# A change to a kernel

A Trainium2 kernel in Tile. Each change is traced through the code before it is run; then its result is given, and at the end why.

## The inputs

From the reference program:

~~~python
D_MODEL = 1024
BATCH = 1
SEQ = 512
DEPTH = 2
CHUNK = 64
N_A_LAYERS = max(1, DEPTH // 2)
N_B_LAYERS = DEPTH - N_A_LAYERS
A_HEADS = 16
A_HEAD_DIM = D_MODEL // A_HEADS
A_LEFT_CHUNKS = 8
A_BAND = (A_LEFT_CHUNKS + 1) * CHUNK
A_MAX_REL = 2 * CHUNK
B_HEADS = 16
B_NOPE_DIM = 64
B_ROPE_DIM = 32
B_V_DIM = 64
B_Q_LORA = 384
B_KV_LORA = 256
ROPE_THETA = 10000.0
Q_BLOCK = 128
FFN_DIM = 2816
CONV_WIDTH = 3
NORM_EPS = 1e-6
NEG_INF = -1e30
DEPTH_2 = 1
EPS = 1e-6
DA_HEADS = 8
DA_HEAD_DIM = 64
DA_WIDTH = DA_HEADS * 2 * DA_HEAD_DIM
ML_HEADS = 4
ML_WIDTH = D_MODEL
ML_HEAD_DIM = ML_WIDTH // ML_HEADS
CONV_WIDTH_2 = 4
D_FF = 2816
FFN_RES = 0.5
N_MOD = 9
_drawn_inputs = setup_inputs
def setup_inputs(seed=0):
    out = dict(first_inputs(seed))
    for name, value in second_inputs(seed + 1).items():
        if name != "x":
            out[name + "_2"] = value
    return out
def setup_inputs(seed=0):
    import zlib
    import numpy as np
    out = dict(_drawn_inputs(seed))
    spreads = {}
    factors = {'norm1_g': 8.0,
     'norm2_g': 5.805,
     'kv_mod_b': 8.0,
     'kv_norm_g': 8.0,
     'b_kv_lat_norm_g': 8.0,
     'b_q_norm_g': 8.0,
     'f_conv_b': 6.303,
     'final_g': 2.865,
     'lambda_q1_2': 45.939,
     'lambda_k1_2': 64.0,
     'lambda_q2_2': 14.592,
     'g_subln_2': 50.846,
     'conv_b_2': 8.0,
     'ml_skip_2': 95.714,
     'g_mlnorm_2': 79.021,
     'g_ff2_2': 11.09,
     'g_ff1_2': 5.992}
    for name, (base, spread) in spreads.items():
        noise = np.random.default_rng([zlib.crc32(name.encode()), seed]).standard_normal(out[name].shape)
        drawn = base * np.exp(spread * noise) if base else spread * noise
        out[name] = __import__('jax').numpy.asarray(drawn.astype(out[name].dtype))
    for name, factor in factors.items():
        out[name] = (out[name] * factor).astype(out[name].dtype)
    return out
~~~

## The kernel

This version passes the check below. Parts that the changes do not touch are left out, as marked.

~~~python
import math
from contextlib import ExitStack
import numpy as np
import concourse.bass as bass
import concourse.tile as tile
from concourse import mybir
from concourse.masks import make_identity
from concourse._compat import with_exitstack
F32 = mybir.dt.float32
F32R = mybir.dt.float32r
I32 = mybir.dt.int32
AF = mybir.ActivationFunctionType
ALU = mybir.AluOpType
PSUM = bass.MemoryType.PSUM
T = 512
P = 128
D = 1024
KD = 8
FF = 2816
KF = 22
CH = 64
NCH = T // CH
EPS = 1e-6
NEG = -1e30
BIG = 3.0e38
PARTS = [(0, 8), (8, 16), (16, 20)]
TAIL = 2
_COLS = [
# ... lines 29 to 36 left out
_OFF = {}
# ... lines 38 to 41 left out
NPAR = _n
def _blocks(w):
    k, n = w.shape
    return np.ascontiguousarray(
        w.reshape(k // P, P, n // P, P).transpose(2, 1, 0, 3).reshape(n // P, P, k)
    )
def _group(b, g):
    n, p, k = b.shape
    return np.ascontiguousarray(b.reshape(n // g, g, p, k).transpose(0, 2, 1, 3).reshape(n // g, p, g * k))
def _slab(w, cols, kts):
    k, n = w.shape
    a = w.reshape(k // P // kts, kts, P, n // cols, cols).transpose(3, 0, 2, 1, 4)
    return np.ascontiguousarray(a.reshape(n // cols, k // P // kts, P, kts * cols))
def _tail(w):
    return _group(_blocks(w[-TAIL * P:]), 4)
def _rows(w, k0, k1, g):
    return _group(_blocks(w[k0 * P:k1 * P]), g)
def _down(o, name, w):
    o[name + "0"] = _rows(w, 0, 8, 1)
    o[name + "1"] = _rows(w, 8, 16, 1)
    o[name + "2"] = _rows(w, 16, 20, 2)
    o[name + "t"] = _tail(w)
def _consts():
# ... lines 65 to 78 left out
    scanm = np.ascontiguousarray(np.stack([
        np.tile(np.where(first, 0.0, 1.0), (4, 1)), np.tile(np.where(first, NEG, 0.0), (4, 1)),
# ... lines 81 to 83 left out
    pl = np.zeros((4, 7, P), np.float32)
# ... lines 85 to 98 left out
def layout(i):
# ... lines 100 to 130 left out
    o["wkr"] = _blocks(np.tile(i["b_wkr"], (1, 4)))
# ... lines 132 to 159 left out
FULL = slice(0, T)
HALVES = (slice(0, T // 2), slice(T // 2, T))
class _Norm:
    def __init__(self, k, gs, sh):
        self.k, self.gs, self.sh = k, gs, sh
        self.accs = [k.tmp(tag="acc", bufs=3) for _ in range(2)]
        self.r, self.t = k.norm_tmps()
        self.u = [k.hl(k.gp, "u", 16) for _ in range(KD)]
    def stat(self, j, cs, fast=False):
        k = self.k
        if fast:
            ins = k.sq(self.accs[1], j, k.h[j], cs, first=j == 0)
        else:
            ins = k.sq(self.accs[j // 4], j, k.h[j], cs, eng=None if j // 4 else k.nc.gpsimd, first=j % 4 == 0)
        if j == 0 and cs.start == 0:
            k.lnexp(ins)
    def sums(self, cs):
        return self.k.colsum([(a, self.k.ones) for a in self.accs], cs)
    def apply(self, cs):
        k = self.k
        k.rsqrt(self.r, self.sums(cs), D, cs, self.t)
        self.write(cs)
    def write(self, cs):
        for j in range(KD):
            self.one(j, self.gs, cs)
    def one(self, j, gs, cs):
        k = self.k
        k.norm_mod(k.h[j], self.r, gs[:, j:j + 1], self.sh[:, j:j + 1], *self.u[j], cs,
                   k.nc.gpsimd if j % 2 else k.nc.vector)
class _Norm2(_Norm):
    def __init__(self, k, g, gs, sh):
        super().__init__(k, gs, sh)
        self.g = g
        self.gg = k.gp.tile([P, 8], F32, tag="gs", bufs=3, name="gg")
        k.nc.vector.tensor_tensor(self.gg, g, gs, ALU.mult)
        self.accs2 = [self.accs.pop(), k.tmp(tag="acc", bufs=3)]
        self.r1 = k.tmp(tag="rr", bufs=2)
    def stat(self, j, cs):
        k = self.k
        ins = k.sq(self.accs[0], j, k.h[j], cs, first=j == 0)
        if j == 0 and cs.start == 0:
            k.lnexp(ins)
        k.sq(self.accs2[j // 4], j, k.h[j], cs, self.g[:, j:j + 1], eng=None if j // 4 else k.nc.gpsimd,
             first=j % 4 == 0)
    def apply(self, cs):
        k, nc = self.k, self.k.nc
        ps = k.colsum([(a, k.epsones) for a in self.accs] + [(a, k.ones) for a in self.accs2], cs)
        k.rsqrt(self.r, ps, D, cs, self.t, eps=(k.eps2, EPS * EPS))
        for j in range(KD):
            self.one(j, self.gg, cs)
    def finish(self):
        k, nc = self.k, self.k.nc
        for cs in HALVES:
            k.rsqrt(self.r1, self.sums(cs), D, cs, self.t)
        for j in range(KD):
            h = k.h[j]
            nc.vector.scalar_tensor_tensor(h, h, self.g[:, j:j + 1], self.r1, ALU.mult, ALU.mult)
class _NormOut(_Norm):
    def __init__(self, k, g):
        self.k, self.g = k, g
        self.accs = [k.tmp(tag="acc", bufs=3) for _ in range(2)]
        self.r, self.t = k.norm_tmps()
    def write(self, cs):
        k, nc = self.k, self.k.nc
        for j in range(KD):
            h = k.h[j][:, cs]
            nc.vector.scalar_tensor_tensor(h, h, self.g[:, j:j + 1], self.r[:, cs], ALU.mult, ALU.mult)
            nc.sync.dma_start(k.out[j][:, cs], h)
class _K:
    def __init__(self, ctx, tc, a, out, dbg=None):
        self.tc, self.nc, self.a, self.out = tc, tc.nc, a, out
        self.dbg = dbg
        pool = lambda name, **k: ctx.enter_context(tc.tile_pool(name=name, bufs=1, **k))
        self.gp = pool("gp")
        self.ps = pool("ps", space=PSUM)
        self.dp = pool("dp", space=bass.MemoryType.DRAM)
        self.bg = []
    def col(self, name, j=0, n=1):
        return self.par[:, _OFF[name] + j: _OFF[name] + j + n]
    def tmp(self, shape=(P, T), dt=F32, tag="tmp", bufs=6):
        return self.gp.tile(list(shape), dt, tag=tag, bufs=bufs, name=tag)
    def pg(self, n=T, tag="g"):
        return self.ps.tile([P, n], F32, tag=tag, bufs={"g": 3, "s": 2, "t": 2, "o": 1}[tag], name="ps_" + tag)
    def wload(self, ap, n=1024):
        nc = self.nc
        r = self.gp.tile([P, 1024], F32, tag="wr", bufs=4, name="wr")
        nc.sync.dma_start(r[:, :n], ap)
        h = self.gp.tile([P, 1024], F32R, tag="wh", bufs=3, name="wh")
        l = self.gp.tile([P, 1024], F32R, tag="wl", bufs=3, name="wl")
        nc.scalar.copy(h[:, :n], r[:, :n])
        nc.vector.tensor_tensor(l[:, :n], r[:, :n], h[:, :n].bitcast(F32), ALU.subtract)
        return h, l
    def mm3(self, ps, wh, wl, xh, xl, start, stop):
        mm = self.nc.tensor.matmul
        mm(ps, wh, xh, start=start, stop=False)
        mm(ps, wh, xl, start=False, stop=False)
        mm(ps, wl, xh, start=False, stop=stop)
    def gemm(self, w, acts, off=0, tag="g"):
        ps = self.pg(tag=tag)
        n = len(acts)
        for k, (xh, xl) in enumerate(acts):
            s = slice(off + k * P, off + k * P + P)
            self.mm3(ps, w[0][:, s], w[1][:, s], xh, xl, k == 0, k == n - 1)
        return ps
    def split(self, src, h, l):
        self.nc.scalar.copy(h, src)
        self.nc.vector.tensor_tensor(l, src, h.bitcast(F32), ALU.subtract)
    def hl(self, pool, tag, bufs, src=None):
        h = pool.tile([P, T], F32R, tag=tag, bufs=bufs, name=tag + "h")
        l = pool.tile([P, T], F32R, tag=tag, bufs=bufs, name=tag + "l")
        if src is not None:
            self.split(src, h, l)
        return h, l
    def run_bg(self, n):
        for _ in range(min(n, len(self.bg))):
            self.bg.pop(0)()
    def sq(self, acc, j, src, cs=FULL, scale=1.0, eng=None, first=False):
        nc = self.nc
        if first:
            return nc.scalar.activation(acc[:, cs], src[:, cs], AF.Square, scale=scale)
        s = self.tmp(tag="sq", bufs=2)
        ins = nc.scalar.activation(s[:, cs], src[:, cs], AF.Square, scale=scale)
        (eng or nc.vector).tensor_tensor(acc[:, cs], acc[:, cs], s[:, cs], ALU.add)
        return ins
    def colsum(self, accs, cs=FULL, tag="s"):
        ps = self.pg(tag=tag)[:, :cs.stop - cs.start]
        for n, (acc, w) in enumerate(accs):
            self.nc.tensor.matmul(ps, w, acc[:, cs], start=n == 0, stop=n == len(accs) - 1)
        return ps
    def lnexp(self, ins):
        with self.tc.issue_after(ins.ins):
            self.preload = self.nc.scalar.preload_act_table_set("natural_log_exp_and_others")
    def rsqrt(self, r, ms, dim, cs, tmp, eps=None):
        nc = self.nc
        r, t = r[:, cs], tmp[:, cs]
        with self.tc.issue_after(self.preload.ins):
            nc.scalar.activation(r, ms, AF.Ln, bias=eps[0] if eps else self.eps, scale=1.0 / dim)
            nc.scalar.activation(r, r, AF.Exp, scale=-0.5)
        nc.vector.scalar_tensor_tensor(t, r, -0.5 / dim, r, ALU.mult, ALU.mult)
        nc.vector.scalar_tensor_tensor(t, ms, (eps[1] if eps else EPS) * dim, t, ALU.add, ALU.mult)
        nc.vector.scalar_tensor_tensor(r, t, 1.5, r, ALU.add, ALU.mult)
    def norm_tmps(self):
        return self.tmp(tag="rr", bufs=2), self.tmp(tag="nt", bufs=1)
    def norm_mod(self, src, r, gs, sh, h, l, cs=FULL, eng=None):
        nc = self.nc
        eng = eng or nc.vector
        t = self.tmp(tag="tn", bufs=2)[:, cs]
        nc.vector.scalar_tensor_tensor(t, src[:, cs], gs, r[:, cs], ALU.mult, ALU.mult)
# ... lines 308 to 330 left out
    def tail_weights(self, pool, tag, wname):
        nc = self.nc
        w = pool.tile([P, 4, 1024], F32R, tag=tag, name="tw")
        for q in range(2):
            r = self.gp.tile([P, 1024], F32, tag="wr", bufs=4, name="wr")
            nc.sync.dma_start(r, self.a[wname][q])
            self.split(r, w[:, q], w[:, 2 + q])
        return w
    def tail(self, tw, acts, gate, norm):
        for cs in HALVES:
            for j in range(8):
                ps = self.pg(tag="gsgtgstg"[j])[:, :T // 2]
                q, off = j // 4, (j % 4) * TAIL * P
                for k in range(TAIL):
                    s = slice(off + k * P, off + k * P + P)
                    self.mm3(ps, tw[:, q, s], tw[:, 2 + q, s], acts[k][0][:, cs], acts[k][1][:, cs],
                             k == 0, k == TAIL - 1)
                self.resid(j, ps, gate[:, j:j + 1], cs)
                norm.stat(j, cs)
            norm.apply(cs)
    def resid(self, j, ps, g, cs=FULL):
        self.nc.vector.scalar_tensor_tensor(self.h[j][:, cs], ps, g, self.h[j][:, cs], ALU.mult, ALU.add)
    def gemm_halves(self, ws, acts):
        pss = [self.pg() for _ in ws]
        for cs in HALVES:
            for w, ps in zip(ws, pss):
                for k, (xh, xl) in enumerate(acts):
                    s = slice(k * P, k * P + P)
                    self.mm3(ps[:, cs], w[0][:, s], w[1][:, s], xh[:, cs], xl[:, cs], k == 0, k == len(acts) - 1)
        return pss
    def gemv(self, j, cact, bias):
        nc = self.nc
        w = self.gp.tile([P, D], F32, tag="wr", bufs=4, name="wr")
        nc.sync.dma_start(w, self.a["mod"][j])
        nc.vector.tensor_tensor_reduce(w, w, cact, 1.0, 0.0, ALU.mult, ALU.add, accum_out=self.mods[:, j:j + 1])
        nc.vector.tensor_tensor(self.mods[:, j:j + 1], self.mods[:, j:j + 1], bias, ALU.add)
    def gain_scale(self, sc, g):
        nc = self.nc
        o = self.gp.tile([P, 8], F32, tag="gs", bufs=3, name="gs")
        nc.vector.scalar_tensor_tensor(o, sc, 1.0, g, ALU.add, ALU.mult)
        return o
    def softmax(self, pool, s, n, add, scale, pn):
        nc = self.nc
        st = self.gp.tile([P, 4], F32, tag="st", bufs=12, name="st")
        p = pool.tile([P, T], F32, tag="p", bufs=pn, name="p")
        nc.vector.tensor_tensor_reduce(p[:, :n], s[:, :n], add, -scale, BIG, ALU.add, ALU.min, accum_out=st[:, 0:1])
        nc.scalar.activation(p[:, :n], p[:, :n], AF.Exp, bias=st[:, 0:1], scale=-1.0, accum_out=st[:, 1:2])
        nc.vector.reciprocal(st[:, 2:3], st[:, 1:2])
        return p, st
    def head(self, pool, probs, v, m):
        nc = self.nc
        pth = pool.tile([P, 13, P], F32R, tag="pth", bufs=2, name="pth")
        ptl = pool.tile([P, 13, P], F32R, tag="ptl", bufs=2, name="ptl")
        for i in range(4):
            p = probs(i)
            t = self.pg(tag="t")
            for j in range(i + 1):
                nc.tensor.transpose(t[:, j * P:(j + 1) * P], p[:, j * P:(j + 1) * P], self.ident)
            sl = slice(i, 4 * i + 1, 3)
            self.split(t[:, :P * (i + 1)].rearrange("p (j q) -> p j q", q=P), pth[:, sl, :], ptl[:, sl, :])
        ps = self.pg(tag="o")
        o = ps[:m, :]
        for j in range(4):
# ... lines 394 to 396 left out
    def vsplit(self, pool, src):
        h = pool.tile([P, 4, P], F32R, tag="vs", bufs=4, name="vsh")
        l = pool.tile([P, 4, P], F32R, tag="vs", bufs=4, name="vsl")
        self.split(src, h, l)
        return h, l
    def pair_out(self, pool, dram, p, ps, e):
        if e == 0:
            self.o32 = pool.tile([P, T], F32, tag="o", bufs=2, name="o")
        self.nc.scalar.copy(self.o32[64 * e:64 * e + 64], ps[0:64, :])
        if e == 1 and p < 7:
            self.nc.sync.dma_start(dram[p], self.o32)
    def pairs_back(self, dram):
        oo = []
        for p in range(8):
            if p < 7:
                t = self.tmp(tag="tn", bufs=2)
                self.nc.sync.dma_start(t, dram[p])
            else:
                t = self.o32
            oo.append(self.hl(self.gp, "u", 16, t))
        return oo
    def build(self):
        nc, a, gp = self.nc, self.a, self.gp
        self.ones = gp.tile([P, P], F32, tag="ones", name="ones")
        nc.gpsimd.memset(self.ones, 1.0)
        self.onesr = gp.tile([P, P], F32R, tag="onesr", name="onesr")
        nc.vector.tensor_copy(self.onesr, self.ones)
        self.ident = gp.tile([P, P], F32, tag="ident", name="ident")
        make_identity(nc, self.ident)
        self.eps = gp.tile([P, 1], F32, tag="eps", name="eps")
        nc.gpsimd.memset(self.eps, EPS)
        self.eps2 = gp.tile([P, 1], F32, tag="eps2", name="eps2")
        nc.gpsimd.memset(self.eps2, EPS * EPS)
        self.epsones = gp.tile([P, P], F32, tag="epsones", name="epsones")
        nc.gpsimd.memset(self.epsones, EPS)
        self.par = gp.tile([P, NPAR], F32, tag="par", name="par")
        self.mods = gp.tile([P, 184], F32, tag="mods", name="mods")
        self.mask = gp.tile([P, T], F32, tag="mask", name="mask")
        nc.gpsimd.memset(self.mask, 0.0)
        nc.gpsimd.memset(self.mask[0:64, 448:512], NEG)
        self.h = [gp.tile([P, T], F32, tag=f"h{k}", name=f"h{k}") for k in range(KD)]
        with self.tc.tile_pool(name="ca", bufs=1) as ca:
            cact = self.c_act(ca, 0)
            nc.sync.dma_start(self.par[:, :56], a["par"][:, :56])
            for k in range(KD):
                nc.sync.dma_start(self.h[k][:, HALVES[0]], a["x"][k][:, HALVES[0]])
            m0, m1 = (lambda j: self.mods[:, 8 * j:8 * j + 8]), (lambda j: self.mods[:, 48 + 8 * j:56 + 8 * j])
            mk, ada = (lambda j: self.mods[:, 96 + 8 * j:104 + 8 * j]), (lambda j: self.mods[:, 112 + 8 * j:120 + 8 * j])
            norm = self.block_a(cact, m0)
            jobs = [(j, 0, "mod_b0") for j in range(40, 48)] + [(j, 96, "kv_mod_b") for j in range(96, 112)] + \
                   [(j, 48, "mod_b1") for j in range(48, 96)]
            self.bg = self.gemv_jobs(cact, jobs)
            with self.tc.tile_pool(name="pr", bufs=1) as pr:
                self.rope_tables(pr)
                norm = self.conv_ffn(0, norm, m0(5), 4, lambda: self.norm_of("kv_norm_g", mk(1), mk(0)))
                cact = self.c_act(ca, 1)
                norm = self.mla(norm, m1)
            self.bg = self.gemv_jobs(cact, [(j, 112, "b_ada") for j in range(112, 184)])
            norm = self.conv_ffn(1, norm, m1(5), 4, lambda: _Norm2(
                self, self.col("final_g", 0, 8), self.gain_scale(ada(1), self.col("g_ff1", 0, 8)), ada(0)))
        norm = self.swiglu("1", norm, ada(2), lambda: self.norm_of("g_mix", ada(4), ada(3)))
        norm = self.mix(norm, ada)
        self.swiglu("2", norm, ada(8), lambda: _NormOut(self, self.col("g_final", 0, 8)))
    def c_act(self, ca, j):
        nc = self.nc
        row = self.gp.tile([P, 1024], F32, tag="wr", bufs=4, name="crow")[0:1]
        nc.sync.dma_start(row, self.a["c"][j:j + 1, :])
        nc.scalar.activation(row, row, AF.Silu)
        c = ca.tile([P, D], F32, tag="cact", name="cact")
        for q in range(2):
            s = slice(q * 512, q * 512 + 512)
            ps = self.pg()
            nc.tensor.matmul(ps, self.ones[0:1, :], row[:, s], start=True, stop=True)
            nc.scalar.copy(c[:, s], ps)
        return c
    def gemv_jobs(self, cact, jobs):
        return [lambda j=j, j0=j0, b=b: self.gemv(j, cact, self.col(b, j - j0)) for j, j0, b in jobs]
    def norm_of(self, g, sc, sh):
        return _Norm(self, self.gain_scale(sc, self.col(g, 0, 8)), sh)
    def dump(self, name, tiles):
        if self.dbg and name in self.dbg:
            for k, t in enumerate(tiles):
                self.nc.sync.dma_start(self.dbg[name][k], t)
    def block_a(self, cact, m0):
        nc, a, gp = self.nc, self.a, self.gp
        gs = gp.tile([P, 8], F32, tag="gs", bufs=3, name="gs")
        norm = _Norm(self, gs, m0(0))
        u = norm.u
        with self.tc.tile_pool(name="pa", bufs=1) as pa:
            v32 = pa.tile([P, 4, 1024], F32, tag="v32", name="v32")
            def modulation(k):
                for j in (8 + k, k):
                    self.gemv(j, cact, self.col("mod_b0", j))
                nc.vector.scalar_tensor_tensor(gs[:, k:k + 1], self.mods[:, 8 + k:9 + k], 1.0,
                                               self.col("norm1_g0", k), ALU.add, ALU.mult)
            for cs in HALVES:
                for k in range(KD):
                    if cs.start:
                        nc.sync.dma_start(self.h[k][:, cs], a["x"][k][:, cs])
                    norm.stat(k, cs, fast=True)
                self.rsqrt(norm.r, self.colsum([(norm.accs[1], self.ones)], cs), D, cs, norm.t)
                if not cs.start:
                    modulation(0)
                    w = self.wload(a["wv"][0])
            nc.sync.dma_start(self.par[:, 56:], a["par"][:, 56:])
            banks = [self.pg(tag=c) for c in "gggsstto"]
            vps = [banks[2 * t:2 * t + 2] for t in range(4)]
            for k in range(KD):
                if k:
                    modulation(k)
                    w = self.wload(a["wv"][k])
                h, l = u[k]
                for q, cs in enumerate(HALVES):
                    norm.one(k, gs, cs)
                    for t in (2 * q, 2 * q + 1):
                        ts = slice(t * P, t * P + P)
                        for c in range(2):
                            ns = slice(c * 512, c * 512 + 512)
                            self.mm3(vps[t][c], h[:, ts], l[:, ts], w[0][:, ns], w[1][:, ns], k == 0, k == KD - 1)
            for t in range(4):
                for c in range(2):
                    cs = slice(c * 512, c * 512 + 512)
                    nc.scalar.copy(v32[:, t, cs], vps[t][c])
            self.bg = self.gemv_jobs(cact, [(j, 0, "mod_b0") for j in range(16, 40)])
            od = [self.dp.tile([P, T], F32, tag=f"oa{p}", name=f"oa{p}") for p in range(7)]
            for p in range(8):
                wq = self.wload(a["wqk"][2 * p])
                ps = self.gemm(wq, u)
                qh, ql = self.hl(pa, "q", 4)
                nc.scalar.activation(qh, ps, AF.Copy, scale=0.125)
                nc.vector.scalar_tensor_tensor(ql, ps, 0.125, qh.bitcast(F32), ALU.mult, ALU.subtract)
                wk = self.wload(a["wqk"][2 * p + 1])
                ps = self.gemm(wk, u)
                kh, kl = self.hl(pa, "k", 4, ps)
                v = self.vsplit(pa, v32[:, :, p * P:p * P + P])
                for e in range(2):
                    b = pa.tile([P, T], F32, tag="b", bufs=2, name="b")
                    nc.sync.dma_start(b, a["bias"][2 * p + e])
                    nc.gpsimd.memset(b[0:64, 448:512], NEG)
                    rs = slice(64 * e, 64 * e + 64)
                    def probs(i):
                        n = P * (i + 1)
                        s = self.pg(tag="s")
                        qs = slice(i * P, i * P + P)
                        self.mm3(s[:, :n], qh[rs, qs], ql[rs, qs], kh[rs, :n], kl[rs, :n], True, True)
                        pr, st = self.softmax(pa, s, n, b[:, 384 - P * i:512], 1.0, 4)
                        nc.vector.tensor_scalar(pr[:, :n], pr[:, :n], st[:, 2:3], None, ALU.mult)
                        return pr
                    self.pair_out(pa, od, p, self.head(pa, probs, [x[:, :, rs] for x in v], 64), e)
                self.run_bg(3)
            out = self.branch_out(pa, od, "wo", m0(2), lambda: self.norm_of("norm2_g0", m0(4), m0(3)))
        self.dump("ha", self.h)
        return out
    def branch_out(self, pool, od, w, gate, mk_norm):
        tw = self.tail_weights(pool, "v32", w + "t")
        oo = self.pairs_back(od)
        for j in range(8):
            x = self.wload(self.a[w][j], 768)
            self.resid(j, self.gemm(x, oo[:6]), gate[:, j:j + 1])
        norm = mk_norm()
        self.tail(tw, oo[6:], gate, norm)
        return norm
    def conv_ffn(self, l, norm, gate, nbg, mk_norm):
        nc, a, gp = self.nc, self.a, self.gp
        u = norm.u
        cw = lambda tap, j: self.col(f"cw{l}", 44 * tap + j)
        def hidden(pf, f, hid):
            ws = [self.wload(a[f"fin{l}"][f + KF * half]) for half in range(2)]
            pss = self.gemm_halves(ws, u) if f == 0 else None
            y = []
            for half in range(2):
                j = f + KF * half
                ps = pss[half] if pss else self.gemm(ws[half], u)
                t = pf.tile([P, T], F32, tag="cv", bufs=6, name="cv")
                nc.scalar.activation(t, ps, AF.Identity, bias=self.col(f"cb{l}", j), scale=cw(2, j))
# ... lines 572 to 581 left out
    def ffn(self, hidden, wd, gate, mk_norm):
        with self.tc.tile_pool(name="pf", bufs=1) as pf:
            for pi, (f0, f1) in enumerate(PARTS):
# ... lines 585 to 593 left out
                for j in range(8):
                    if j % g == 0:
                        w = self.wload(self.a[f"{wd}{pi}"][j // g])
                    self.resid(j, self.gemm(w, hid, (j % g) * n * P), gate[:, j:j + 1])
            self.run_bg(1000)
            norm = mk_norm()
            self.tail(tw, last, gate, norm)
        return norm
    def rope(self, pool, ps, cos, sin, h, l):
        nc = self.nc
        s = pool.tile([P, T], F32, tag="rt", bufs=2, name="rt")
        nc.vector.stream_shuffle(s, ps, [(j + 16) % 32 for j in range(32)])
        t = pool.tile([P, T], F32, tag="rt", bufs=2, name="rt")
        nc.vector.tensor_tensor(t, ps, cos, ALU.mult)
        nc.vector.tensor_tensor(s, s, sin, ALU.mult)
        nc.vector.tensor_tensor(t, t, s, ALU.add)
        self.split(t, h, l)
    def rope_tables(self, pr):
        nc, a = self.nc, self.a
        hpi = pr.tile([P, 1], F32, tag="hpi", name="hpi")
        nc.gpsimd.memset(hpi, math.pi / 2)
        sgn = pr.tile([P, 1], F32, tag="sgn", name="sgn")
# ... lines 616 to 619 left out
        self.cos = pr.tile([P, T], F32, tag="cos", name="cos")
        self.sin = pr.tile([P, T], F32, tag="sin", name="sin")
        with self.tc.tile_pool(name="pq", bufs=1) as pool:
            pi32 = pool.tile([P, T], I32, tag="pos", name="pos")
            nc.sync.dma_start(pi32, a["pos"].to_broadcast([P, T]))
            ang = pool.tile([P, T], F32, tag="ang", name="ang")
            nc.vector.tensor_copy(ang, pi32)
            nc.vector.tensor_scalar(ang, ang, self.col("inv_freq"), None, ALU.mult)
            n = pool.tile([P, T], F32, tag="n", name="n")
# ... lines 629 to 642 left out
    def mla(self, norm, m1):
        nc, a, gp = self.nc, self.a, self.gp
        with self.tc.tile_pool(name="pm", bufs=1) as pm:
# ... lines 646 to 649 left out
            for ps in self.gemm_halves(ws, u):
                t = pm.tile([P, T], F32, tag="k", bufs=4, name="lat")
                nc.scalar.copy(t, ps)
                ck32.append(t)
            w = self.wload(a["wkr"][0])
            psk = self.gemm(w, u)
            gs1 = self.gain_scale(m1(1), self.col("norm1_g1", 0, 8))
            u1 = [self.hl(gp, "u", 16) for _ in range(KD)]
# ... lines 658 to 661 left out
            for j in range(3):
                w = self.wload(a["wdq"][j])
                t = pm.tile([P, T], F32, tag="q", bufs=4, name="lat")
                nc.scalar.copy(t, self.gemm(w, u1))
                cq32.append(t)
            ck = self.latent_norm(ck32, 256, "lat_g")
            v32 = pm.tile([P, 4, 1024], F32, tag="v32", name="v32")
            for c in range(2):
                w = self.wload(a["wuv"][c])
                for t in range(4):
                    ts = slice(t * P, t * P + P)
                    ps = self.pg()
                    for k in range(2):
                        ks = slice(k * 512, k * 512 + 512)
                        self.mm3(ps, ck[k][0][:, ts], ck[k][1][:, ts], w[0][:, ks], w[1][:, ks], k == 0, k == 1)
                    cs = slice(c * 512, c * 512 + 512)
                    nc.scalar.copy(v32[:, t, cs], ps)
            cq = self.latent_norm(cq32, 384, "q_norm_g")
            scale = (64 + 32) ** -0.5
            od = [self.dp.tile([P, T], F32, tag=f"ob{p}", name=f"ob{p}") for p in range(7)]
            for p in range(8):
# ... lines 683 to 685 left out
                if p % 2 == 0:
                    wuq = self.wload(a["wuq"][p // 2], 768)
                    qr = self.hl(gp, "u", 16)
                    self.rope(pm, self.gemm(wqr, cq, 384 * ((p // 2) % 2)), cos, sin, *qr)
                kn = self.hl(pm, "k", 4, self.gemm(wuk, ck, 256 * (p % 4)))
                qn = self.hl(pm, "q", 4, self.gemm(wuq, cq, 384 * (p % 2)))
                v = self.vsplit(pm, v32[:, :, p * P:p * P + P])
                for e in range(2):
# ... lines 694 to 696 left out
                    def probs(i):
                        n = P * (i + 1)
                        s = self.pg(tag="s")
                        qs = slice(i * P, i * P + P)
                        self.mm3(s[:, :n], qn[0][rs, qs], qn[1][rs, qs], kn[0][rs, :n], kn[1][rs, :n], True, False)
                        self.mm3(s[:, :n], qr[0][rr, qs], qr[1][rr, qs], kr[0][rr, :n], kr[1][rr, :n], False, True)
                        pr, st = self.softmax(pm, s, n, self.mask[:, 384 - P * i:512], scale, 4)
                        nc.vector.tensor_scalar(pr[:, :n], pr[:, :n], st[:, 2:3], None, ALU.mult)
                        return pr
# ... lines 706 to 709 left out
    def swiglu(self, n, norm, gt, mk_norm):
        nc, a, gp = self.nc, self.a, self.gp
        u = norm.u
        hg = gp.tile([P, 8], F32, tag="hg", bufs=2, name="hg")
        nc.vector.tensor_scalar(hg, gt, 0.5, None, ALU.mult)
        def hidden(pf, f, hid):
            if f == 1 and isinstance(norm, _Norm2):
                norm.finish()
            ws = [self.wload(a[f"w{n}{c}"][f]) for c in "gu"]
            pss = self.gemm_halves(ws, u) if f == 0 else [self.gemm(w, u) for w in ws]
            t = pf.tile([P, T], F32, tag="cv", bufs=4, name="cv")
            nc.scalar.activation(t, pss[0], AF.Silu)
            nc.vector.tensor_tensor(t, pss[1], t, ALU.mult)
            hid.append(self.hl(pf, "hid", 24, t))
# ... lines 724 to 726 left out
    def mix(self, norm, ada):
        nc, a, gp = self.nc, self.a, self.gp
        u = norm.u
        with self.tc.tile_pool(name="px", bufs=1) as px:
            mg = self.diff(u, px)
            self.mlstm(u, mg)
            with self.tc.tile_pool(name="pt", bufs=1) as pt:
# ... lines 734 to 736 left out
                for j in range(8):
                    w = self.wload(a["wout"][j], 768)
                    self.resid(j, self.gemm(w, mm[:6]), gt[:, j:j + 1])
                norm = self.norm_of("g_ff2", ada(7), ada(6))
                self.tail(tw, mm[6:], gt, norm)
        self.dump("hx", self.h)
        return norm
    def mlstm(self, u, mg):
        nc, a, gp = self.nc, self.a, self.gp
        dram = {n: [self.dp.tile([P, T], F32, tag=f"{n}{j}", name=f"{n}{j}") for j in range(8)]
                for n in ("mv", "xc", "xs", "so", "sg", "y")}
        for n in ("mq", "mk"):
            dram[n] = [self.dp.tile([4, P, T], F32, tag=f"{n}{h}", name=f"{n}{h}") for h in range(4)]
        with self.tc.tile_pool(name="pl", bufs=1) as pl:
            plc = pl.tile([4, 7 * P], F32, tag="plc", name="plc")
            nc.sync.dma_start(plc, a["pl"])
            tri = pl.tile([P, P], F32, tag="tri", name="tri")
            nc.sync.dma_start(tri, a["tri"])
            slr = [pl.tile([P, T], F32, tag="slr", bufs=2, name="slr") for _ in range(2)]
            for q in range(2):
                nc.sync.dma_start(slr[q], a["slr"][q])
            brow = pl.tile([4, T], F32, tag="brow", name="brow")
            self.ml_prep(pl, u, dram, plc, slr, brow)
            self.ml_heads(pl, u, mg, dram, plc, tri, slr, brow)
    def ml_prep(self, pp, u, dram, plc, slr, b):
        nc, a = self.nc, self.a
        wr = self.gp.tile([P, 1024], F32, tag="wr", bufs=4, name="wif32")
# ... lines 764 to 767 left out
        wif = pp.tile([P, 24, 40], F32R, tag="wifr", name="wifr")
        nc.scalar.copy(wif, wif32)
        nc.vector.tensor_tensor(wif[:, :, 32:40], wif32[:, :, 32:40], wif[:, :, 0:8].bitcast(F32), ALU.subtract)
        big = lambda: pp.tile([P, T], F32, tag="stg", bufs=5, name="stg")
        gps = self.pg(tag="s")
        def conv(j):
            w = self.wload(a["wxm"][j])
            ps = self.gemm(w, u, tag="t")
            x = pp.tile([P, 4, T], F32R, tag="xs", bufs=4, name="xs")
            self.split(ps, x[:, 0], x[:, 1])
# ... lines 778 to 786 left out
        def project(h, xs):
            for ni, n in enumerate("vqk"):
                w = self.wload(a[f"wm{n}"][h], 512)
                for e in range(2):
                    ps = self.gemm(w, [x[n != "v"] for x in xs], 256 * e)
                    if n == "v":
                        t = big()
                        nc.scalar.copy(t, ps)
                        nc.sync.dma_start(dram["mv"][2 * h + e], t)
                        x = self.hl(pp, "qk", 6, t)
# ... lines 797 to 810 left out
        for j in range(8):
# ... lines 812 to 814 left out
            t = big()
            nc.scalar.activation(t, self.gemm(w, u), AF.Sigmoid)
            nc.sync.dma_start(dram["so"][j], t)
            x = big()
# ... lines 819 to 821 left out
    def ml_gates(self, pp, gps, plc, slr, b):
        nc, a = self.nc, self.a
        rows = [x[0:8, q] for x in [pp.tile([P, 4, T], F32, tag="xs", bufs=4, name="rows") for _ in range(2)]
                for q in range(4)]
        row = lambda name: rows.pop()
        gl = row("gl_")
        nc.scalar.copy(gl, gps[32:40, :])
        gt = row("gt")
        nc.vector.scalar_tensor_tensor(gt, gps[0:8, :], self.col("b_if")[0:8], gl, ALU.add, ALU.add)
# ... lines 831 to 846 left out
        sml = pp.tile([4, 32], F32, tag="sml", name="sml")
# ... lines 848 to 856 left out
        def spread():
            psd = self.pg(tag="t")
            nc.tensor.matmul(psd[:, 0:8], plc[:, 2 * P:3 * P], sml[:, 8:16], start=True, stop=True)
            dz = pp.tile([P, 24], F32, tag="dz", name="dz")
# ... lines 861 to 863 left out
            nc.vector.tensor_tensor_scan(dz[:, 17:24], dz[:, 8:15], dz[:, 0:7], 0.0, ALU.mult, ALU.add)
            ps = self.pg(tag="s")
            nc.tensor.matmul(ps, plc[:, 0:P], ig, start=True, stop=True)
            nc.vector.tensor_tensor(slr[0], ps, slr[0], ALU.add)
            ps = self.pg(tag="s")
            nc.tensor.matmul(ps, plc[:, P:2 * P], cm, start=True, stop=True)
            nc.vector.tensor_tensor(slr[1], ps, slr[1], ALU.add)
            nc.vector.tensor_tensor(c3(slr[1]), c3(slr[1]), dz[:, 16:24].unsqueeze(2).to_broadcast([P, 8, CH]), ALU.add)
        return spread
    def ml_heads(self, pl, u, mg, dram, plc, tri, slr, b):
        nc, a, gp = self.nc, self.a, self.gp
        def back(n, j):
            t = pl.tile([P, T], F32, tag="stg", bufs=5, name=n)
            nc.sync.dma_start(t, dram[n][j])
            return t
        def back4(n, h):
            t = pl.tile([P, 4, T], F32R, tag="xs", bufs=4, name=n)
            nc.gpsimd.dma_start(t, dram[n][h].rearrange("b p t -> p b t"))
            return [(t[:, e], t[:, 2 + e]) for e in range(2)]
        tiny = pl.tile([P, 1], F32, tag="tiny", name="tiny")
        nc.gpsimd.memset(tiny, 1e-36)
        lneps = pl.tile([P, 1], F32, tag="lneps", name="lneps")
        nc.gpsimd.memset(lneps, math.log(2 * EPS))
        def scores(h):
            ksl, qsl = back4("mk", h), back4("mq", h)
            x = pl.tile([P, 4, T], F32R, tag="xs", bufs=4, name="sw").rearrange("p a t -> p (a t)")
            x2 = pl.tile([P, T], F32R, tag="qk", bufs=6, name="sw2")
            sw = [(x[:, 0:512], x[:, 512:1024]), (x[:, 1024:1408], x[:, 1408:1792]),
                  (x2[:, 0:256], x2[:, 256:512]), (x[:, 1792:1920], x[:, 1920:2048])]
            hr = slice(32 * h, 32 * h + 10)
            for j in range(4):
                n = T - P * j
                js = slice(P * j, P * j + P)
                s = self.pg(tag="s")
                for e in range(2):
                    self.mm3(s[:, :n], ksl[e][0][:, js], ksl[e][1][:, js], qsl[e][0][:, P * j:], qsl[e][1][:, P * j:],
                             e == 0, e == 1)
                ar = self.pg(tag="t")
                nc.tensor.matmul(ar[:, :n], slr[0][hr, js], slr[1][hr, P * j:], start=True, stop=True)
                nc.vector.tensor_tensor(ar[:, :P], ar[:, :P], tri, ALU.add)
                wt = pl.tile([P, T], F32, tag="wt", bufs=2, name="wt")
                nc.scalar.activation(wt[:, :n], ar[:, :n], AF.Exp)
                nc.vector.scalar_tensor_tensor(wt[:, :n], s[:, :n], 1.0 / 16.0, wt[:, :n], ALU.mult, ALU.mult)
                self.split(wt[:, :n], *sw[j])
            return sw
        def values(h):
            v32 = [back("mv", 2 * h + e) for e in range(2)]
            vt = []
            for tp in range(2):
                ps = self.pg(tag="s")
                for t2 in range(2):
                    for e in range(2):
                        t = 2 * tp + t2
                        nc.tensor.transpose(ps[:, 256 * t2 + P * e:256 * t2 + P * e + P],
                                            v32[e][:, t * P:t * P + P], self.ident)
                vt.append(self.hl(pl, "qk", 6, ps))
            return vt
        def output(h, sw, vt):
            num = []
            for e in range(2):
                ps = self.pg()
                for j in range(4):
                    vs = slice(256 * (j % 2) + P * e, 256 * (j % 2) + P * e + P)
                    self.mm3(ps[:, P * j:], vt[j // 2][0][:, vs], vt[j // 2][1][:, vs], *sw[j], j == 0, j == 3)
                num.append(ps)
            den = self.pg(tag="o")
            for j in range(4):
                for q in range(2):
                    nc.tensor.matmul(den[:, P * j:], self.onesr, sw[j][q], start=j + q == 0, stop=j + q == 4)
            return num, den
        def normed(h, num, den):
            em = self.pg()
            nc.tensor.matmul(em, plc[:, (3 + h) * P:(4 + h) * P], b, start=True, stop=True)
            et = pl.tile([P, T], F32, tag="dt", bufs=1, name="et")
            ins = nc.scalar.activation(et, em, AF.Exp, bias=lneps, scale=2.0)
            if h == 0:
                self.lnexp(ins)
            acc = self.tmp(tag="acc", bufs=3)
            nc.scalar.activation(acc, den, AF.Square, scale=math.sqrt(2 * EPS))
            nc.vector.tensor_tensor(acc, acc, et, ALU.max)
            for e in range(2):
                self.sq(acc, e, num[e])
            r, t = self.norm_tmps()
            self.rsqrt(r, self.colsum([(acc, self.ones)], tag="o"), 256, FULL, t, eps=(tiny, 1e-36))
            y = []
            for e in range(2):
                j = 2 * h + e
                so, xs = back("so", j), back("xs", j)
                t = self.tmp(tag="tn", bufs=2)
                nc.vector.scalar_tensor_tensor(t, num[e], self.col("g_mlnorm", j), r, ALU.mult, ALU.mult)
                nc.vector.tensor_tensor(t, t, so, ALU.mult)
                nc.vector.tensor_tensor(t, t, xs, ALU.add)
                if h < 3:
                    nc.sync.dma_start(dram["y"][j], t)
                y.append(t)
            return y
        def gate(j):
            w = self.wload(a["wgb"][j])
            t = pl.tile([P, T], F32, tag="stg", bufs=5, name="sg")
            nc.scalar.copy(t, self.gemm(w, u))
            nc.sync.dma_start(dram["sg"][j], t)
        sw, vt = scores(0), values(0)
        for h in range(4):
            gate(2 * h)
            nxt = scores(h + 1) if h < 3 else None
            gate(2 * h + 1)
            o = output(h, sw, vt)
            if h < 3:
                vt = values(h + 1)
            y = normed(h, *o)
            sw = nxt
        ybs = [self.hl(gp, "u", 16, back("y", j)) for j in range(6)] + [self.hl(gp, "u", 16, t) for t in y]
        for js in ((0, 1, 2), (3, 4, 5), (6, 7)):
            ws = [self.wload(a["wpb"][j]) for j in js]
            pss = [self.pg() for _ in js]
            for ks in ((0, 6), (6, 8)):
                for w, ps in zip(ws, pss):
                    for k in range(*ks):
                        s = slice(k * P, k * P + P)
                        self.mm3(ps, w[0][:, s], w[1][:, s], *ybs[k], k == 0, k == 7)
            for j, ps in zip(js, pss):
                t = back("sg", j)
                nc.scalar.activation(t, t, AF.Sigmoid)
                nc.vector.tensor_tensor(t, ps, t, ALU.mult)
                nc.vector.tensor_tensor(mg[j], mg[j], t, ALU.add)
    def diff(self, u, px):
        nc, a, gp = self.nc, self.a, self.gp
        ya = []
        y32 = [px.tile([P, T], F32, tag="mg", bufs=8, name="y") for _ in range(8)]
        with self.tc.tile_pool(name="pd", bufs=1) as pd:
            cos = pd.tile([P, T], F32, tag="cos", name="cos")
            sin = pd.tile([P, T], F32, tag="sin", name="sin")
            nc.sync.dma_start(cos, a["ropec"][0])
            nc.sync.dma_start(sin, a["ropec"][1])
            lv = pd.tile([P, 4, 64], F32, tag="lv", name="lv")
            for j in range(4):
                nc.sync.dma_start(lv[:, j], a["lam"][j:j + 1, :].to_broadcast([P, 64]))
            lc = pd.tile([P, 4], F32, tag="lc", name="lc")
            for j in range(2):
                nc.vector.tensor_tensor_reduce(lv[:, 2 * j], lv[:, 2 * j], lv[:, 2 * j + 1], 1.0, 0.0, ALU.mult,
                                               ALU.add, accum_out=lc[:, j:j + 1])
            nc.scalar.activation(lc[:, 0:2], lc[:, 0:2], AF.Exp)
            nc.vector.tensor_tensor(lc[:, 2:3], lc[:, 1:2], lc[:, 0:1], ALU.subtract)
            nc.vector.tensor_scalar(lc[:, 2:3], lc[:, 2:3], -0.2, None, ALU.add)
            gsub = pd.tile([P, 1], F32, tag="gsub", name="gsub")
            nc.vector.tensor_scalar(gsub, self.col("g_subln"), 0.8, None, ALU.mult)
            for hd in range(8):
                if hd % 2 == 0:
                    ws = [self.wload(a["dv"][hd // 2, kk]) for kk in range(2)]
                    v32 = pd.tile([P, 4, 256], F32, tag="v32", bufs=1, name="v32")
                    for t in range(4):
                        ts = slice(t * P, t * P + P)
                        ps = self.pg()[:, :256]
                        for k in range(KD):
                            w, ks = ws[k // 4], slice((k % 4) * 256, (k % 4) * 256 + 256)
                            self.mm3(ps, u[k][0][:, ts], u[k][1][:, ts], w[0][:, ks], w[1][:, ks], k == 0, k == 7)
                        nc.scalar.copy(v32[:, t], ps)
                v = self.vsplit(pd, v32[:, :, (hd % 2) * P:(hd % 2) * P + P])
                qk = []
                for q in range(2):
                    w = self.wload(a["dqk"][2 * hd + q])
                    x = self.hl(pd, "qk", 6)
                    self.rope(pd, self.gemm(w, u), cos, sin, *x)
                    qk.append(x)
                (qh, ql), (kh, kl) = qk
                def probs(i):
                    n = P * (i + 1)
                    qs = slice(i * P, i * P + P)
                    pp = []
                    for c in range(2):
                        rs = slice(64 * c, 64 * c + 64)
                        s = self.pg(tag="s")
                        self.mm3(s[:, :n], qh[rs, qs], ql[rs, qs], kh[rs, :n], kl[rs, :n], True, True)
                        pp.append(self.softmax(pd, s, n, self.mask[:, 384 - P * i:512], 0.125, 4))
                    (p0, s0), (p1, s1) = pp
                    nc.vector.tensor_scalar(p0[:, :n], p0[:, :n], s0[:, 2:3], None, ALU.mult)
                    nc.vector.tensor_tensor(s1[:, 3:4], s1[:, 2:3], lc[:, 2:3], ALU.mult)
                    nc.vector.scalar_tensor_tensor(p0[:, :n], p1[:, :n], s1[:, 3:4], p0[:, :n], ALU.mult, ALU.add)
                    return p0
                ops = self.head(pd, probs, v, P)
                nc.scalar.copy(y32[hd], ops)
                sq = pd.tile([P, T], F32, tag="hn", bufs=2, name="hs")
                nc.scalar.activation(sq, ops, AF.Square)
                r = pd.tile([P, T], F32, tag="hn", bufs=2, name="hr")
                self.rsqrt(r, self.colsum([(sq, self.ones)], tag="o"), 128, FULL, sq)
                nc.vector.scalar_tensor_tensor(y32[hd], y32[hd], gsub, r, ALU.mult, ALU.mult)
            ga = [self.gemm(self.wload(a["wga"][j]), u) for j in range(2)]
            slots = [("qk", 6)] * 6 + [("vs", 4)] * 4 + [("p", 4)] * 4 + [("rt", 2)] * 2
            yas = []
            for j, y in enumerate(y32):
                h, l = [pd.tile([P, T], F32R, tag=t, bufs=n, name="yh") for t, n in slots[2 * j:2 * j + 2]]
# ... lines 1055 to 1057 left out
            for j in range(8):
                t = pd.tile([P, T], F32, tag="hn", bufs=2, name="sg")
                nc.scalar.activation(t, ga.pop(0), AF.Sigmoid)
                m = px.tile([P, T], F32, tag="mg", bufs=8, name="mg")
                nc.vector.tensor_tensor(m, self.gemm(self.wload(a["wpa"][j]), yas), t, ALU.mult)
                mg.append(m)
                if j < 6:
                    ga.append(self.gemm(self.wload(a["wga"][j + 2]), u))
        return mg
@with_exitstack
def body(ctx, tc, a, out, dbg=None):
    _K(ctx, tc, a, out, dbg).build()
def kernel(**inputs):
# ... lines 1071 to 1074 left out
    aps = {
        n: nc.dram_tensor(n, v.shape, mybir.dt.from_np(v.dtype), kind="ExternalInput").ap()
        for n, v in arrays.items()
    }
    out = nc.dram_tensor("out_0_dram", (KD, P, T), F32, kind="ExternalOutput").ap()
# ... lines 1080 to 1085 left out
~~~

## The check

Each version is built for the chip and then run in the instruction-level simulator with its race detector on. The run must end, and the outputs must be finite and agree with the reference within bounds. A version can fail by a data race, a semaphore race, a deadlock, NaN or inf, wrong values, a read of memory that it has not written, or a refusal by the build. The simulator fills memory that was never written with NaN and refuses most reads of bytes that still belong to an earlier tile. Tile gives a tile its slot at its first write; tiles of one tag take their slots in the order in which the code first writes them, while other ready work may be reordered; a deadlock over slots is found when the kernel is built. The race detector takes semaphore waits and drains, with what follows from them, as order. Queue order serves between TensorE's matmuls and transposes, except in the row-tile case below; on another engine it does not order a compute instruction's write after an earlier compute instruction's read, whatever the distance. It also counts as data races, when nothing orders them, two engines on one PSUM bank and 32-partition quadrant, reads included; two matmuls from different row tiles of one tiling mode into one bank and quadrant; and two Pool instructions in which different Q7 cores both read or both write the same 16 partitions, the cores being counted from each operand's start partition. A wait on an engine's compute instruction covers its earlier compute instructions. Most reads of SBUF or PSUM bytes last written under another tensor's name are refused, padding included.

## Change 1, to the kernel above

~~~diff
--- before.py
+++ after.py
@@ -239,7 +239,7 @@
     def tmp(self, shape=(P, T), dt=F32, tag="tmp", bufs=6):
         return self.gp.tile(list(shape), dt, tag=tag, bufs=bufs, name=tag)
     def pg(self, n=T, tag="g"):
-        return self.ps.tile([P, n], F32, tag=tag, bufs={"g": 3, "s": 2, "t": 2, "o": 1}[tag], name="ps_" + tag)
+        return self.ps.tile([P, n], F32, tag=tag, bufs={"g": 2, "s": 3, "t": 2, "o": 1}[tag], name="ps_" + tag)
     def wload(self, ap, n=1024):
         nc = self.nc
         r = self.gp.tile([P, 1024], F32, tag="wr", bufs=4, name="wr")
@@ -499,7 +499,7 @@
                     modulation(0)
                     w = self.wload(a["wv"][0])
             nc.sync.dma_start(self.par[:, 56:], a["par"][:, 56:])
-            banks = [self.pg(tag=c) for c in "gggsstto"]
+            banks = [self.pg(tag=c) for c in "ggssstto"]
             vps = [banks[2 * t:2 * t + 2] for t in range(4)]
             for k in range(KD):
                 if k:
@@ -932,7 +932,7 @@
                     nc.tensor.matmul(den[:, P * j:], self.onesr, sw[j][q], start=j + q == 0, stop=j + q == 4)
             return num, den
         def normed(h, num, den):
-            em = self.pg()
+            em = self.pg(tag="t")
             nc.tensor.matmul(em, plc[:, (3 + h) * P:(4 + h) * P], b, start=True, stop=True)
             et = pl.tile([P, T], F32, tag="dt", bufs=1, name="et")
             ins = nc.scalar.activation(et, em, AF.Exp, bias=lneps, scale=2.0)
@@ -960,7 +960,7 @@
         def gate(j):
             w = self.wload(a["wgb"][j])
             t = pl.tile([P, T], F32, tag="stg", bufs=5, name="sg")
-            nc.scalar.copy(t, self.gemm(w, u))
+            nc.scalar.copy(t, self.gemm(w, u, tag="t"))
             nc.sync.dma_start(dram["sg"][j], t)
         sw, vt = scores(0), values(0)
         for h in range(4):
@@ -973,7 +973,7 @@
             y = normed(h, *o)
             sw = nxt
         ybs = [self.hl(gp, "u", 16, back("y", j)) for j in range(6)] + [self.hl(gp, "u", 16, t) for t in y]
-        for js in ((0, 1, 2), (3, 4, 5), (6, 7)):
+        for js in ((0, 1), (2, 3), (4, 5), (6, 7)):
             ws = [self.wload(a["wpb"][j]) for j in js]
             pss = [self.pg() for _ in js]
             for ks in ((0, 6), (6, 8)):
~~~

### Trace

**1. Hunks.**
- `pg`: "g" goes from 3 to 2 banks, "s" from 2 to 3, with "t" 2 and "o" 1 unchanged.
- `block_a`: the tag string `"gggsstto"` becomes `"ggssstto"`, in eight [P,512] tiles.
- `normed`: `em` moves from "g" to "t".
- `gate`: its `gemm` moves from "g" to "t".
- Output of `ml_heads`: `js` triples become pairs, changing lengths of `ws` and `pss`.

**2. Space.** Each tile is 512 fp32 = 2 KiB, one bank. 2+3+2+1 = 8, and the Trainium skill's PSUM page gives 8 banks per partition. The total fits exactly, as 3+2+2+1 did.

**3. `banks`.** The string has g×2, s×3, t×2, o×1, equal to the new bufs. `vps` pairs are t=0: g,g; t=1: s,s; t=2: s,t; t=3: t,o. Could the third "s" wait for ever on the two `colsum` tiles written earlier? Those are read by `self.rsqrt(norm.r, ...)` for both halves, and neither read depends on `vps`. At k=0 the order of first writes is g g s s s t t o, the list's order. At k=1..7, `modulation(k)` and `wload` take no PSUM. At k=7 `stop` is set, and `nc.scalar.copy(v32[:, t, cs], vps[t][c])` frees every bank before `gemm(wq, u)`. This closes on that copy.

**4. Does any printed place hold three "g" tiles?**
- `gemm_halves`: `hidden` in `conv_ffn` and `swiglu` passes two weights. For `mla` the list is in lines left out; the printed use of `ck` has two entries (`for k in range(2)`, dim 256), agreeing with two.
- `psk` is one tile; its reader lies in left-out lines, and each later `gemm` in `mla` as printed is consumed at once.
- `head`, `probs`, `colsum` use t, o, s. `tail` consumes each `ps` in `resid` before the next.

**5. `diff`, the tightest place.** `ga` opens with two "g" tiles, filling both banks. At j=0 the sigmoid on `ga.pop(0)` reads ga0 and frees bank A; the `wpa[0]` gemm takes A, with ga1 still in B; `tensor_tensor(m, ...)` frees A; `wga[2]` then takes A. At j=1 ga1 is read, `wpa[1]` takes B, and `wga[3]` follows it. At j=5 `wga[7]` is the last append; j=6 and j=7 only drain. The peak is two. Because `ga.append` comes after the product is read, no third bank is needed.

**6. `ml_heads`, live sets.** For h=0: `gate(0)` takes a "t", consumed by `scalar.copy`; `scores(1)` takes s and t four times, each consumed before the next; `gate(1)` takes t; `output` takes two "g" for `num` and "o" for `den`; `values(1)` takes s; `normed` takes "t" for `em`, freed by the Exp into `et`. `colsum(tag="o")` needs `den` released, which the Square into `acc` does beforehand. `num` stays in both "g" banks until the two `scalar_tensor_tensor` calls. At h=1 and h=2 the gates no longer ask for "g", and the next `num` waits only on that reader. At h=3 `nxt` is None and the same holds. Every slot wait points backward in code order, so no cycle forms.

**7. Row tiles in the "t" banks.** `ar` contracts rows `32*h` to `32*h+10`, while `em` contracts rows 0..3 of `plc`. Can `em` land in a bank with an `ar` matmul still in flight? Queue order is not enough across row tiles of one tiling mode in one bank and quadrant. But the slot passes on only after `ar`'s accessors: `tensor_tensor(ar[:, :P], ...)` and the Exp on `ar[:, :n]`, which itself waited for the matmul. `em`'s write waits for that Exp. In the other direction, the next `ar` waits for the Exp into `et`. Both are ordered by semaphore, with no bank shared live between engines.

**8. Pairs.** (0,1), (2,3), (4,5), (6,7) cover 0..7 once. `ws` holds two of three `wh`/`wl` slots; `pss` two of two "g". For each ps, k runs 0..5 then 6..7, starting at k=0 and stopping at 7, in its own bank, so no `start` clears the other's bits. The first pair waits for h=3's `num` readers, which depend on no `wpb`. `back("sg", j)` reads what all eight gates wrote.

**9. Operands.** `em` and the gate result are still fp32 PSUM read by ScalarE; `activation` and `copy` may read there. Nothing else moves. `lnexp(ins)` still gets the same activation.

**10. Weighing.** The riskiest new arrangement is `diff`'s `ga` on two "g" banks, closed by the append after `mg.append(m)`; next is `em` beside `ar`, closed by the Exp's read. The residue is left-out lines that might hold a third "g". The forecast is a pass.

Verdict before the run: it passes the check (chance of passing: 88 in 100).

### Result

The version passed the check.

## Why change 1 passed

A near version deadlocked:

~~~text
DeadlockException: Deadlock detected!
Tile wh_19165 (needed by I-19167, InstTensorCopy from kernel.py::249) is waiting for a slot of tag 'wh' (without tag= or offset=, a tile's tag is its name) of pool 'gp' (bufs=3); all of that tag's slots are held by wh_18834, wh_18934, wh_19065.
Tile ps_g_18791 (needed by I-18792, InstMatmult from kernel.py::936) is waiting for a slot of tag 'g' of pool 'ps' (bufs=2); all of that tag's slots are held by ps_g_18734, ps_g_18747.
[cut]
~~~

From that version to this one:

~~~diff
--- before.py
+++ after.py
@@ -933,5 +933,5 @@
             return num, den
         def normed(h, num, den):
-            em = self.pg()
+            em = self.pg(tag="t")
             nc.tensor.matmul(em, plc[:, (3 + h) * P:(4 + h) * P], b, start=True, stop=True)
             et = pl.tile([P, T], F32, tag="dt", bufs=1, name="et")
@@ -961,5 +961,5 @@
             w = self.wload(a["wgb"][j])
             t = pl.tile([P, T], F32, tag="stg", bufs=5, name="sg")
-            nc.scalar.copy(t, self.gemm(w, u))
+            nc.scalar.copy(t, self.gemm(w, u, tag="t"))
             nc.sync.dma_start(dram["sg"][j], t)
         sw, vt = scores(0), values(0)
~~~

The tightest place is `normed`. `output` returns two "g" tiles in `num`, and "g" now has two banks. Their last reader is `scalar_tensor_tensor(t, num[e], self.col("g_mlnorm", j), r, ...)`. That needs `r` from `rsqrt`, hence `acc`, hence `tensor_tensor(acc, acc, et, ALU.max)`, hence `et`, which is the Exp of `em`. If `em` also wants "g", it waits for `num`, and `num` waits for `em`.

The near version had `em = self.pg()`. Its message puts `ps_g_18791` at an InstMatmult waiting for "g", held by `ps_g_18734` and `ps_g_18747`. By the hunk's line numbers, line 936 is the matmul into `em`, so `ps_g_18791` is `em`; the two "g" tiles that the code writes just before it are the `num` tiles. The `wh` wait is likely a consequence: later weights cannot be released behind the stopped matmul.

`em = self.pg(tag="t")` breaks the cycle, because earlier "t" tiles have readers that do not depend on `num`. With "g" at 3, `em` had a third bank. The rule, from the code and the message: a tile must not need a slot whose holders are released only by work that depends on that tile. The move of `gate` to "t" is not shown to be necessary: with only `em` moved, not run.

On a chip. No chip run of this version is shown, and a pass in the simulator leaves that open.

The trace in hindsight. Step 6 decides it: `num` fills both "g" banks until its two final readers, and `em` sits in "t", released by the Exp into `et`. It stops short of the dependence of those readers on `em` through `r`, `acc` and `et`, so the cycle that the retag prevents is never written out. Step 10 ranks `diff`'s `ga` and `em` beside `ar` first, whereas the near version stopped at `em` against `num`.

Recounted: 2+3+2+1 = 8 banks, the `ga` peak of two, and the pairs covering 0 to 7 all hold. Step 4 rested partly on left-out lines for `mla` and the reader of `psk`; the pass settles that no slot deadlock arises there in the build.

To carry over. When a PSUM tag loses a bank, list the tiles of that tag still live at each new request, and check whether their last readers depend on the tile being requested.
